# Adaptively modulated block with convolution, gating, two attentions, feed-forwards and pooling

A Trainium2 kernel in raw Bass, and a series of changes to it. Each change is traced through the code, then its result is given.

The kernel keeps the residual in SBUF and streams weight blocks through four RAW buffers. ACT and the DVE split most blocks into a high and a low float32r part, and the PE multiplies them into PS[0] and PS[1]. The att6 phase runs four iterations; each projects FQ, FK, VF and NQ, builds the fox bias from two CSEL matmuls, and then treats 32 attention items. Each item passes from the PE (qk) to the DVE (score), ACT (exp), the DVE (norm), the PE (turn), ACT (take) and the PE (pv), over eight SC slots, three PT slots and a few PSUM banks. Counting semaphores, raised by the producing instruction and awaited with counts computed from the iteration and the item, order the engines.

## The inputs

The reference program's inputs, by name, type and shape:

~~~text
x: float32 [1, 512, 1024]
c: float32 [1, 1024]
ada_w: float32 [1, 1024, 6144]
ada_b: float32 [1, 6144]
norm1_g: float32 [1, 1024]
w_in: float32 [1, 1024, 2048]
b_in: float32 [1, 2048]
a_ln_g: float32 [1, 512]
a_ln_b: float32 [1, 512]
a_spatial_w: float32 [1, 8, 128, 128]
a_spatial_b: float32 [1, 8, 128]
b_conv_w: float32 [1, 31, 512]
b_conv_b: float32 [1, 512]
b_gn_g: float32 [1, 512]
b_gn_b: float32 [1, 512]
out_norm_a_g: float32 [1, 512]
out_norm_b_g: float32 [1, 512]
w_out: float32 [1, 1024, 1024]
norm2_g: float32 [1, 1024]
w_ffn_in: float32 [1, 1024, 5632]
w_ffn_out: float32 [1, 2816, 1024]
ada_f_w: float32 [1024, 2048]
ada_f_b: float32 [2048]
norm_f_g: float32 [1024]
norm_g_2: float32 [2, 4, 1024]
attn_w_in_2: float32 [1, 1024, 2848]
fox_b_f_2: float32 [1, 8]
nsa_cmp_pe_2: float32 [1, 2, 32, 64]
nsa_cmp_w1_2: float32 [1, 2, 2048, 64]
nsa_cmp_w2_2: float32 [1, 2, 64, 64]
attn_w_out_2: float32 [1, 1024, 1024]
pool_w_2: float32 [1, 4, 256, 256]
pool_scale_2: float32 [1, 1024]
ffn_w_gate_2: float32 [2, 1024, 2816]
ffn_w_up_2: float32 [2, 1024, 2816]
ffn_w_down_2: float32 [2, 2816, 1024]
~~~

## The kernel

This version passes the check below. Parts that the changes do not touch are left out, as marked.

~~~python
from contextlib import ExitStack
import numpy as np
import concourse.bass as bass
from concourse import mybir
F32 = mybir.dt.float32
F32R = mybir.dt.float32r
ALU = mybir.AluOpType
ACT = mybir.ActivationFunctionType
P = 128
S = 512
D = 1024
C = D // P
TC = S // P
DA = D // 2
CA = DA // P
HA = 8
GB = 8
TAPS = 31
FF = 2816
CF = FF // P
KH = CF // 2
NH = 8
DH = 64
NCMP = (S // 16) - 1
CMPB = 32
DVE_TAPS = 8
EPS = 1e-6
NEG = -1e30
_SIZES = [("c", 8), ("ada_b", 64), ("norm1", 8), ("norm2", 8), ("normf", 8), ("b_in", 16), ("gn_g", 4),
          ("gn_b", 4), ("conv_b", 4), ("conv_w", 4 * TAPS), ("on_a", 4), ("on_b", 4), ("norm_g2", 64),
          ("pool_s", 8)]
COL = {}
# ... lines 33 to 36 left out
NVEC = _at
ADA_N = 8
ADA_A = 2 * C
ADA_B = (ADA_N - 2) * C
R_P1 = ADA_A // 4
G = {"w_out": 2, "ffi0": 11, "ffo0": 4, "att5": 2, "att6": 4, "att_out": 2, "ffi1": 11, "ffo1": 4,
# ... lines 43 to 50 left out
def build_program(nc, xT, vec, ada_w, w_in, w_out, ffi, ffo, ln_rows, ws, bs, att_w, att_out, bf, pe, w1, w2,
                  pool_w, f2i, f2o, outT):
    ctx = ExitStack()
    with ctx:
        def sb(name, shape, dt=F32):
            return ctx.enter_context(nc.sbuf_tensor(name, shape, dt))
        def sem(name):
            return ctx.enter_context(nc.semaphore(name))
        RAW = [sb(f"raw{i}", [P, KH * P]) for i in range(4)]
        WH = [sb(f"w_hi{i}", [P, KH * P], F32R) for i in range(2)]
        WL = [sb(f"w_lo{i}", [P, KH * P], F32R) for i in range(2)]
        X = sb("x_res", [P, C, S])
        HH = sb("h_hi", [P, C, S], F32R)
        HL = sb("h_lo", [P, C, S], F32R)
        TMP = sb("tmp", [P, 2, S])
        TMP2 = sb("tmp2", [P, 2, S])
        VEC = sb("vec_sb", [P, NVEC])
        MOD = sb("mod", [P, 64])
        GS = sb("gs", [P, 3, C])
        PG = sb("pool_gs", [P, C])
        CACT = sb("c_act", [P, C])
        IDN = sb("ident", [P, P])
        ONE = sb("ones", [P, P])
        STAT = sb("stat", [P, 16])
        NHALF = sb("nhalf", [P, 4])
        ACC = TMP2[:, 0, :]
        DG = TMP2[:, 1, :]
        LX, LA, LE, NG = TMP[0:NH, 0, :], TMP[0:NH, 1, :], TMP2[0:NH, 0, :], TMP2[0:3 * NH, 1, :]
        PS = [ctx.enter_context(nc.psum_tensor(f"bank{i}", [P, S], F32)) for i in range(8)]
        NS, RB = PS[6], PS[7]
        with ExitStack() as life:
            def lb(name, shape, dt=F32):
                return life.enter_context(nc.sbuf_tensor(name, shape, dt))
            U = lb("u_act", [P, CA, S])
            V = lb("v_act", [P, CA, S])
            Y = lb("y_pad", [P, CA, S + TAPS - 1])
            SIG = lb("sig", [P, S])
            CV = lb("conv", [P, CA, S])
            VT = lb("v_tok", [P, TC, DA])
            LNR = lb("ln_rows_sb", [P, 2, DA])
            WS = lb("ws_sb", [P, HA, P])
            BS = lb("bs_sb", [P, CA, P])
            YA = V
            GD = lb("gd", [P, P])
            GSEL = lb("gsel", [P, 2])
            SELG = lb("selg", [GB, CA, P])
            BN = lb("bn", [P, TC, 6])
            MV = lb("mv", [P, TC, 2])
            R32 = lb("r32", [P, 3, 32])
            AAC = lb("ada_acc", [P, ADA_N, D])
            AWB = lb("ada_w", [P, 4, D])
            R8 = SIG[0:GB, :]
        with ExitStack() as life:
            def lb2(name, shape, dt=F32):
                return life.enter_context(nc.sbuf_tensor(name, shape, dt))
            with ExitStack() as sub:
                W1B = sub.enter_context(nc.sbuf_tensor("w1b", [P, 2, CMPB, P], F32))
            AH = lb2("ao_hi", [P, C, S], F32R)
            AL = lb2("ao_lo", [P, C, S], F32R)
            W2B = lb2("w2b", [P, 2, P])
            PEB = lb2("peb", [P, 2, CMPB])
            BF = lb2("bf_sb", [NH, 1])
            LF = lb2("log_f_sum", [NH, S])
            CTK = lb2("c_tok", [P, TC, NH])
            GT = lb2("g_tok", [P, TC, 3 * NH])
            with ExitStack() as sub:
                KE = sub.enter_context(nc.sbuf_tensor("ke", [P, 2, NCMP, CMPB], F32))
            FB = lb2("fox_bias", [P, 2, 10 * P])
            G1 = lb2("g1", [P, 2, NCMP])
            KCF = lb2("kcf", [P, 2, NCMP])
            VCT = lb2("vct", [NCMP, P])
            KS = lb2("k_slc", [P, S])
            KW = lb2("k_win", [P, S])
            VF = lb2("vf", [P, S])
            VST = lb2("v_slc_tok", [P, TC, P])
            VWT = lb2("v_win_tok", [P, TC, P])
            FQ = lb2("fq", [P, S])
            FK = lb2("fk", [P, S])
            NQ = lb2("nq", [P, S])
            FVT = lb2("fv_tok", [P, TC, P])
            CSEL = lb2("c_sel", [NH, 2, S])
            DM = lb2("dist", [P, S])
            DC = lb2("dist_cmp", [P, TC, NCMP])
            CM = lb2("mask_cmp", [P, TC, NCMP])
            ALB = lb2("alibi", [P, 2, S])
            CLB = lb2("alibi_cmp", [P, 2, TC, NCMP])
            SL = lb2("slopes", [P, NH])
            CTS = lb2("c_tok_it", [P, TC, 2])
            GTS = lb2("g_it", [P, TC, 2, 4])
            SC = lb2("scores", [P, 8, S])
            PT = lb2("p_t", [P, 3, S])
            AST = lb2("att_stat", [P, 3, 32])
        with ExitStack() as life:
            def lb3(name, shape, dt=F32):
                return life.enter_context(nc.sbuf_tensor(name, shape, dt))
            FH = lb3("hid_hi", [P, CF, S], F32R)
            FL = lb3("hid_lo", [P, CF, S], F32R)
            M = lb3("m_out", [P, C, S])
        with ExitStack() as life:
            PUT = life.enter_context(nc.sbuf_tensor("pool_u", [P, C, S], F32))
            PCS = life.enter_context(nc.sbuf_tensor("pool_cs", [P, 2, S + 16], F32))
            PINV = life.enter_context(nc.sbuf_tensor("pool_inv", [P, 4, S], F32))
            PIN = life.enter_context(nc.sbuf_tensor("pool_in", [P, C, S], F32))
            PTM = life.enter_context(nc.sbuf_tensor("pool_tmp", [P, 2, S], F32))
# ... lines 155 to 180 left out
            def __init__(self, count, at, n_acc_):
                self.count = count
                self.sq, self.used, self.acc, self.t, self.hi, self.lo = at
                self.acc_end = at[2] + n_acc_
# ... lines 185 to 193 left out
        def split_hi(n, par, s, kc, rnd, first=False):
            nc.scalar.wait_ge(ld[s], 16 * (rnd + 1))
            if not first:
                nc.scalar.wait_ge(mm, n - 1)
            nc.scalar.activation(WH[par][:, 0:kc * P], RAW[s][:, 0:kc * P], ACT.Copy).then_inc(whi, 1)
        def split_lo(n, par, s, kc):
            nc.vector.wait_ge(whi, n + 1)
            nc.vector.tensor_tensor(WL[par][:, 0:kc * P], RAW[s][:, 0:kc * P],
                                    WH[par][:, 0:kc * P].bitcast(F32), ALU.subtract).then_inc(wlo, 1)
        def groups(eng, count, uniform, body):
            n = count if uniform else count - 1
            if n:
                with eng.Fori(0, n) as g:
                    body(g, False)
            if not uniform:
                body(count - 1, True)
        def follow(name):
            return {"w_out": (C, ROUND["ffi0"]), "ffi0": (KH, ROUND["ffo0"]), "ffo0": (C, ROUND["att5"]),
                    "att5": (C, ROUND["att6"]), "att6": (C, ROUND["att_out"]), "att_out": (C, ROUND["ffi1"]),
                    "ffi1": (KH, ROUND["ffo1"]), "ffo1": None, "ffi2": (KH, ROUND["ffo2"]), "ffo2": None}[name]
        def kc_of(name):
            return KH if name.startswith("ffo") else C
        def phase_splits(name, eng, step, evac):
            kc, nxt = kc_of(name), follow(name)
            uniform = nxt is not None and nxt[0] == kc
            def body(g, last):
                for t in range(4):
                    n = N0[name] + 4 * g + t
                    if t < 2:
                        step(n + 2, t % 2, t + 2, kc, ROUND[name] + g)
                    elif not last:
                        step(n + 2, t % 2, t - 2, kc, ROUND[name] + g + 1)
                    elif nxt is not None:
                        step(n + 2, t % 2, t - 2, nxt[0], nxt[1])
                    evac(g, t)
            groups(eng, G[name], uniform, body)
        def act_step(n, par, s, kc, rnd):
            split_hi(n, par, s, kc, rnd)
        def dve_step(n, par, s, kc, rnd):
            split_lo(n, par, s, kc)
# ... lines 234 to 244 left out
        def pe_phase(name, hi, lo, ready):
            with nc.tensor.Fori(0, G[name]) as g:
                for t in range(4):
                    nc.tensor.wait_ge(ev[t % 2], O0[name] // 2 + 2 * g + t // 2)
                    block(N0[name] + 4 * g + t, t % 2, C, hi, lo, 0, PS[t % 2], True, True,
                          ready if t == 0 else None)
# ... lines 251 to 258 left out
        def pe_sum(nj_):
            nc.tensor.wait_ge(n_acc, nj_.acc_end)
            for i in range(TC):
                m = nc.tensor.matmul(NS[:, i:i + 1], ACC[:, i * P:(i + 1) * P], ONE[:, 0:1], start=True, stop=True)
            m.then_inc(n_used, 1)
        def pe_bcast(nj_):
            nc.tensor.wait_ge(n_dg, nj_.count)
            nc.tensor.matmul(RB[:, :], ONE[:, :], DG, start=True, stop=True).then_inc(n_rb, 1)
        def dve_diag(nj_, width):
            nc.vector.wait_ge(n_used, nj_.used + 1)
            nc.vector.tensor_scalar(STAT[:, 0:4], NS[:, 0:4], 1.0 / width, EPS, ALU.mult, ALU.add).then_inc(n_ms, 1)
            nc.vector.wait_ge(n_rs, nj_.count)
            nc.vector.tensor_tensor(DG.rearrange("p (i t) -> p i t", i=TC),
# ... lines 272 to 274 left out
        def pool_rsqrt(nj_):
            nc.gpsimd.wait_ge(n_ms, nj_.count)
            nc.gpsimd.tensor_tensor(STAT[:, 4:8], STAT[:, 0:4], NHALF[:, 0:4], ALU.pow).then_inc(n_rs, 1)
        def sq_p1(k):
            return (U if k < CA else V)[:, k % CA, :]
        def sq_m(k):
            return M[:, k, :]
        def act_squares(nj_, K, src, ready, dst):
            for k in range(K):
                ready(k)
                nc.scalar.activation(dst(k), src(k), ACT.Square).then_inc(n_sq, 1)
        def pool_sum(nj_, K, sq):
            nc.gpsimd.wait_ge(n_sq, nj_.sq + 1)
            for k in range(1, K):
                nc.gpsimd.wait_ge(n_sq, nj_.sq + k + 1)
                if k > 1:
                    nc.gpsimd.wait_ge(n_acc, nj_.acc + k - 1)
                nc.gpsimd.tensor_tensor(ACC, sq(k), sq(0) if k == 1 else ACC, ALU.add).then_inc(n_acc, 1)
        def act_parts(nj_, K, k0=0, shift=None):
            for k in range(K):
# ... lines 295 to 297 left out
                else:
                    nc.scalar.activation(HH[:, k0 + k, :], TMP[:, k % 2, :], ACT.Identity,
                                         bias=shift(k)).then_inc(n_hi, 1)
        def dve_parts(nj_, K, src, gain, k0=0, shift=None):
            nc.vector.wait_ge(n_rb, nj_.count)
# ... lines 303 to 318 left out
        def vcol(name, k):
            return VEC[:, COL[name] + k:COL[name] + k + 1]
        def dve_clear_acc(nj_):
            nc.vector.memset(ACC, 0.0).then_inc(n_acc, 1)
        def dve_gated(nj_, name, m, b, gate0):
            cnt = O0[name] // 2
            nc.vector.wait_ge(mm, m[1])
            nc.vector.scalar_tensor_tensor(X[:, bass.ds(m[0], 1), :], PS[b][:, :].rearrange("p (a s) -> p a s", a=1),
                                           MOD[:, bass.ds(gate0 + m[0], 1)], X[:, bass.ds(m[0], 1), :],
                                           ALU.mult, ALU.add).then_inc(ev[b], 1)
            nc.vector.wait_ge(n_sq, nj_.sq + m[0] + 1)
            nc.vector.wait_ge(n_acc, nj_.acc + m[0] + 1)
            nc.vector.tensor_tensor(ACC, ACC, TMP[:, b, :], ALU.add).then_inc(n_acc, 1)
        def act_gated(nj_, name, m, b, half):
            nc.scalar.wait_ge(ev[b], O0[name] // 2 + half + 1)
            nc.scalar.activation(TMP[:, b:b + 1, :], X[:, bass.ds(m, 1), :], ACT.Square).then_inc(n_sq, 1)
        def act_m(nj_, name, m, b, done, gain, sqscale=None):
            nc.scalar.wait_ge(mm, done)
# ... lines 337 to 343 left out
        def dve_m(nj_, name, m, b, half):
            nc.vector.wait_ge(ev[b], O0[name] // 2 + half + 1)
            nc.vector.wait_ge(n_acc, nj_.acc + m + 1)
            nc.vector.tensor_tensor(ACC, ACC, TMP[:, b, :], ALU.add).then_inc(n_acc, 1)
        def dve_add_normed(nj_, xs):
            nc.vector.wait_ge(n_rb, nj_.count)
            def add(k):
                nc.vector.wait_ge(n_t, nj_.t + k + 1)
                nc.vector.tensor_tensor(X[:, k, :], X[:, k, :], TMP[:, k % 2, :], ALU.add).then_inc(xs, 1)
            for k in range(C):
                if k >= 2:
# ... lines 355 to 370 left out
        def dve_ffi(name, s, g, t):
            j, o = 2 * g + t // 2, O0[name] // 2 + 2 * g + t // 2
            if t % 2 == 1:
# ... lines 374 to 379 left out
                nc.vector.tensor_tensor(FL[:, bass.ds(j, 1), :], TMP2[:, t // 2:t // 2 + 1, :],
                                        FH[:, bass.ds(j, 1), :].bitcast(F32), ALU.subtract).then_inc(s["hid_lo"], 1)
        j1 = {k: sem("p1_" + k) for k in (
            "vt", "vtc", "bn", "bna", "msv", "rsv", "ln1", "ln", "conv", "gm", "xc", "sq", "var", "v32", "sd", "rc",
# ... lines 384 to 391 left out
        KIND = ("fox", "cmp", "slc", "win")
        def item(x):
            g, j = divmod(x, 4)
            i, half = divmod(g, 2)
            return KIND[j], i, half, (NCMP if j == 1 else (i + 1) * P)
        def foff(i):
            return (0, P, 3 * P, 6 * P)[i]
# ... lines 399 to 402 left out
            def load(s, src, width):
                sp.dma_start(RAW[s][:, 0:width], src).then_inc(ld[s], 16)
            def ada_block(i):
                return ada_w[bass.ds(i, 1), :, :].rearrange("a p n -> (a p) n")
# ... lines 407 to 413 left out
            def load_ada(i, src):
                sp.dma_start(AWB[:, i % 4, :], src).then_inc(ld_ada[i % 4], 16)
# ... lines 416 to 437 left out
            def stream(name, src, width, base=0, first=0):
                with sp.Fori(first, G[name]) as g:
                    for s in range(4):
                        sp.wait_ge(wlo, N0[name] + 4 * g + s - 3)
                        load(s, src[bass.ds(base + 4 * g + s, 1), :, :].rearrange("a p n -> (a p) n"), width)
# ... lines 443 to 463 left out
        def _(pool):
            cnt = [0]
            def chain(ins):
                cnt[0] += 1
                ins.then_inc(pool_chain, 1)
                pool.wait_ge(pool_chain, cnt[0])
# ... lines 470 to 490 left out
            with pool.Fori(0, ADA_N - 2) as j:
                acc = AAC[:, bass.ds(2 + j, 1), :].rearrange("p a n -> p (a n)")
                for k in range(C):
# ... lines 494 to 496 left out
                    pool.sem_inc(wait_held, 1)
                    pool.tensor_tensor(acc, AWB[:, k % 4, :], acc, ALU.add).then_inc(ada_used, 1)
            pool.wait_ge(ld_ws, 16)
            pool.affine_select(out=WS[:, :, :], in_=WS[:, :, :], compare_op=ALU.is_ge, fill=0.0, base=0,
# ... lines 501 to 557 left out
        def _(pe_):
            def ada_sums(j, bank, sem_, count):
                pe_.wait_ge(sem_, count)
                for k in range(C):
                    m = pe_.matmul(bank[:, C * j + k:C * j + k + 1], AAC[:, j, k * P:(k + 1) * P], ONE[:, 0:1],
                                   start=True, stop=True)
                m.then_inc(ada_sum, 1)
# ... lines 565 to 584 left out
            for c in range(CA):
                pe_.wait_ge(j1["conv"], TAPS * (c + 1))
                if c >= 2:
                    pe_.wait_ge(j1["xc"], c - 1)
                pe_.matmul(PS[4 + c % 2][:, :], GD[:, :], CV[:, c, :], start=True, stop=True).then_inc(j1["gm"], 1)
            for c in range(CA):
                pe_.wait_ge(j1["sq"], c + 1)
# ... lines 592 to 613 left out
            for c in range(CA):
                if c >= 2:
                    pe_.wait_ge(j1["gx"], c - 1)
                pe_.matmul(PS[4 + c % 2][:, :], SELG[:, c, :], R8[:, :], start=True, stop=True).then_inc(j1["gb"], 1)
            pe_sum(nj["na"])
            pe_bcast(nj["na"])
# ... lines 620 to 636 left out
            pe_bcast(nj["q0"])
            def lin(name, g, t, ready=None):
                pe_.wait_ge(ev[t % 2], O0[name] // 2 + 2 * g + t // 2)
                block(N0[name] + 4 * g + t, t % 2, C, HH, HL, 0, PS[t % 2], True, True, ready)
# ... lines 641 to 661 left out
            for kv in range(2):
                pe_.wait_ge(a5["g1"], kv + 1)
                pe_.matmul(PS[2 + kv][:, 64:64 + NCMP], W2B[:, kv, :], G1[:, kv, :], start=True,
                           stop=True).then_inc(a5["kc2"], 1)
            def v_turn(dst, bank, wait_for, cnt, done, src):
                pe_.wait_ge(wait_for, cnt)
                for i in range(TC):
                    m = pe_.transpose(bank[:, i * P:(i + 1) * P], src[:, i * P:(i + 1) * P], IDN[:, :])
                m.then_inc(done, 1)
            pe_.wait_ge(a5["ctc"], 2)
            v_turn(VST, PS[4], ev[1], O0["att5"] // 2 + 3, a5["vt"], VF)
            lin("att5", 1, 2)
            lin("att5", 1, 3)
            pe_.wait_ge(a5["kcf"], 2)
            pe_.transpose(PS[2][0:NCMP, P:2 * P], KCF[:, 1, :], IDN[:, :]).then_inc(a5["vct"], 1)
            v_turn(VWT, PS[5], ev[1], O0["att5"] // 2 + 4, a5["vt"], VF)
            with pe_.Fori(0, 4) as it:
                for t in range(4):
                    lin("att6", it, t)
                for half in range(2):
                    pe_.wait_ge(a6["csel"], 2 * it + half + 1)
                    pe_.matmul(PS[2 + half][:, :], ONE[0:NH, :], CSEL[:, half, :], start=True,
                               stop=True).then_inc(a6["cb"], 1)
                pe_.wait_ge(ev[0], O0["att6"] // 2 + 2 * it + 2)
                for i in range(TC):
                    m = pe_.transpose(PS[4][:, i * P:(i + 1) * P], VF[:, i * P:(i + 1) * P], IDN[:, :])
                m.then_inc(a6["fvt"], 1)
                pe_.wait_ge(ev[1], O0["att6"] // 2 + 2 * it + 2)
                pe_.wait_ge(a6["fbm"], 8 * it + 8)
                def qk(x):
                    kind, i, half, L = item(x)
                    if x >= 2:
                        pe_.wait_ge(a6["sc"], 32 * it + x - 1)
                    q = slice(64 * half, 64 * half + 64)
                    lhs = (FQ if kind == "fox" else NQ)[q, i * P:(i + 1) * P]
                    rhs = {"fox": FK[q, 0:L], "cmp": KCF[q, 0, :], "slc": KS[q, 0:L], "win": KW[q, 0:L]}[kind]
                    pe_.matmul(PS[2 + x % 2][:, 0:L], lhs, rhs, start=True, stop=True).then_inc(a6["qk"], 1)
                def turn(x):
                    kind, i, half, L = item(x)
                    pe_.wait_ge(a6["nm"], 32 * it + x + 1)
                    if x >= 2:
                        pe_.wait_ge(a6["pt"], 32 * it + x - 1)
                    elif x == 0:
                        pe_.wait_ge(a6["fvc"], it + 1)
                    bank = PS[4 + x % 2]
                    if kind == "cmp":
                        m = pe_.transpose(bank[0:NCMP, 0:P], SC[:, x % 8, 0:NCMP], IDN[:, :])
                    else:
                        for j in range(i + 1):
                            m = pe_.transpose(bank[:, j * P:(j + 1) * P], SC[:, x % 8, j * P:(j + 1) * P], IDN[:, :])
                    m.then_inc(a6["tr"], 1)
                def pv(x):
                    kind, i, half, L = item(x)
                    pe_.wait_ge(a6["pt"], 32 * it + x + 1)
                    q = slice(64 * half, 64 * half + 64)
                    bank = PS[6] if kind == "fox" else PS[7]
                    dst = bank[q, i * P:(i + 1) * P]
                    if kind == "cmp":
                        m = pe_.matmul(dst, VCT[:, q], PT[0:NCMP, x % 3, 0:P], start=True, stop=False,
                                       skip_group_check=True)
                    else:
                        vt = {"fox": FVT, "slc": VST, "win": VWT}[kind]
                        for j in range(i + 1):
                            m = pe_.matmul(dst, vt[:, j, q], PT[:, x % 3, j * P:(j + 1) * P],
                                           start=(kind == "fox" and j == 0),
                                           stop=(kind != "slc" and j == i), skip_group_check=True)
                    m.then_inc(a6["pv"], 1)
                for g in range(9):
                    a, b = 4 * g, 4 * g - 4
                    if g < 8:
                        qk(a)
                        qk(a + 1)
                    if g > 0:
                        turn(b)
                    if g < 8:
                        qk(a + 2)
                    if g > 0:
                        turn(b + 1)
                        pv(b)
                    if g < 8:
                        qk(a + 3)
                    if g > 0:
                        turn(b + 2)
                        pv(b + 1)
                        turn(b + 3)
                        pv(b + 2)
                        pv(b + 3)
            with pe_.Fori(0, G["att_out"]) as g:
                for t in range(4):
                    if t == 0:
                        pe_.wait_ge(a6["ol"], 8)
                    pe_.wait_ge(ev[t % 2], O0["att_out"] // 2 + 2 * g + t // 2)
                    block(N0["att_out"] + 4 * g + t, t % 2, C, AH, AL, 0, PS[t % 2], True, True)
            pe_sum(nj["r1"])
            pe_bcast(nj["r1"])
# ... lines 757 to 785 left out
        def _(act):
# ... lines 787 to 793 left out
            for n in range(16):
# ... lines 795 to 800 left out
                if n < 8:
                    if n % 2:
                        if c >= 1:
                            act.wait_ge(ev[0], c + 1)
                        act.activation(SIG[:, :], PS[1][:, :], ACT.Sigmoid, bias=vcol("b_in", n)).then_inc(ev[1], 1)
                elif n < 12:
                    act.activation(V[:, n - 8, :], PS[b][:, :], ACT.Gelu, bias=vcol("b_in", n)).then_inc(ev[b], 1)
                else:
                    act.activation(U[:, n - 12, :], PS[b][:, :], ACT.Gelu, bias=vcol("b_in", n)).then_inc(ev[b], 1)
                for i in range(3 * n, 3 * n + 3):
                    act.wait_ge(ld_ada[i % 4], 16 * (i // 4 + 1))
# ... lines 812 to 841 left out
            def evac5(g, t):
                act.wait_ge(mm, N0["att5"] + 4 * g + t + 1)
                bank, b = PS[t % 2], t % 2
                if (g, t) == (0, 0):
                    act.wait_ge(ld_att, 16 * 7)
                    act.activation(LX, bank[0:NH, :], ACT.Identity, bias=BF[:, 0:1]).then_inc(ev[b], 1)
                    act.wait_ge(a5["abs"], 1)
                    act.activation(LE, LA, ACT.Exp, scale=-1.0).then_inc(a5["ex"], 1)
                    act.wait_ge(a5["ex"], 1)
                    act.activation(LA, LE, ACT.Ln, bias=1.0).then_inc(a5["lnx"], 1)
                elif (g, t) == (0, 1):
                    act.activation(NG, bank[0:3 * NH, :], ACT.Sigmoid).then_inc(ev[b], 1)
                elif (g, t) == (1, 0):
                    act.activation(KS[:, :], bank[:, :], ACT.Copy).then_inc(ev[b], 1)
                elif (g, t) == (1, 1):
                    act.activation(VF[:, :], bank[:, :], ACT.Copy).then_inc(ev[b], 1)
                    for kv in range(2):
                        act.wait_ge(a5["hc"], kv + 1)
                        act.activation(G1[:, kv, :], PS[2 + kv][:, 0:NCMP], ACT.Gelu_apprx_tanh).then_inc(a5["g1"], 1)
                    for kv in range(2):
                        act.wait_ge(a5["kc2"], kv + 1)
                        act.activation(KCF[:, kv, :], PS[2 + kv][:, 64:64 + NCMP], ACT.Copy).then_inc(a5["kcf"], 1)
                    act.wait_ge(a5["vt"], 1)
                    act.activation(VST[:, :, :], PS[4][:, :].rearrange("p (a b) -> p a b", a=TC), ACT.Copy).then_inc(a5["vtc"], 1)
                elif (g, t) == (1, 2):
                    act.activation(KW[:, :], bank[:, :], ACT.Copy).then_inc(ev[b], 1)
                elif (g, t) == (1, 3):
                    act.activation(VF[:, :], bank[:, :], ACT.Copy).then_inc(ev[b], 1)
                    act.wait_ge(a5["vct"], 1)
                    act.activation(VCT[:, :], PS[2][0:NCMP, P:2 * P], ACT.Copy).then_inc(a5["vctc"], 1)
                    act.wait_ge(a5["vt"], 2)
                    act.activation(VWT[:, :, :], PS[5][:, :].rearrange("p (a b) -> p a b", a=TC), ACT.Copy).then_inc(a5["vtc"], 1)
            for g in range(2):
                for t in range(4):
                    split_hi(N0["att5"] + 4 * g + t + 2, t % 2, (t + 2) % 4, C, ROUND["att5"] + g + (t >= 2))
                    evac5(g, t)
            def heads(it):
                for half in range(2):
                    act.wait_ge(a6["cb"], 2 * it + half + 1)
                    for i in range(TC):
                        act.activation(FB[:, half, foff(i):foff(i) + (i + 1) * P], PS[2 + half][:, 0:(i + 1) * P],
                                       ACT.Identity, bias=CTS[:, i, half:half + 1], scale=-1.0).then_inc(a6["fb"], 1)
                act.wait_ge(a6["fvt"], it + 1)
                act.activation(FVT[:, :, :], PS[4][:, :].rearrange("p (a b) -> p a b", a=TC), ACT.Copy).then_inc(a6["fvc"], 1)
                def exp(x):
                    kind, i, half, L = item(x)
                    act.wait_ge(a6["sc"], 32 * it + x + 1)
                    if kind == "cmp":
                        act.activation(SC[:, x % 8, 0:L], SC[:, x % 8, 0:L], ACT.Exp, scale=-1.0,
                                       bias=AST[:, 0, x:x + 1]).then_inc(a6["ex"], 1)
                    else:
                        act.activation(SC[:, x % 8, 0:L], SC[:, x % 8, 0:L], ACT.Exp, scale=-1.0,
                                       bias=AST[:, 0, x:x + 1], accum_out=AST[:, 1, x:x + 1]).then_inc(a6["ex"], 1)
                def take(x):
                    kind, i, half, L = item(x)
                    act.wait_ge(a6["tr"], 32 * it + x + 1)
                    if x >= 3:
                        act.wait_ge(a6["pv"], 32 * it + x - 2)
                    if kind == "cmp":
                        act.activation(PT[0:NCMP, x % 3, 0:P], PS[4 + x % 2][0:NCMP, 0:P], ACT.Copy).then_inc(a6["pt"], 1)
                    else:
                        act.activation(PT[:, x % 3, 0:L], PS[4 + x % 2][:, 0:L], ACT.Copy).then_inc(a6["pt"], 1)
                for g in range(9):
                    for j in range(4):
                        if g < 8:
                            exp(4 * g + j)
                        if g > 0:
                            take(4 * g - 4 + j)
                act.wait_ge(a6["pv"], 32 * it + 32)
                act.activation(AH[:, bass.ds(it, 1), :], PS[6][:, :].rearrange("p (a s) -> p a s", a=1),
                               ACT.Copy).then_inc(a6["oh"], 1)
                act.activation(AH[:, bass.ds(it + 4, 1), :], PS[7][:, :].rearrange("p (a s) -> p a s", a=1),
                               ACT.Copy).then_inc(a6["oh"], 1)
            def evac6(g, t):
                act.wait_ge(mm, N0["att6"] + 4 * g + t + 1)
                bank, b = PS[t % 2], t % 2
                dst = (FQ, FK, VF, NQ)[t]
                act.activation(dst[:, :], bank[:, :], ACT.Copy, scale=(1.0, 0.125)[t in (0, 3)]).then_inc(ev[b], 1)
                if t == 3:
                    heads(g)
            phase_splits("att6", act, act_step, evac6)
            def m_phase(name, r, norm_col):
                if name.startswith("ffo"):
                    phase_splits(name, act, act_step, lambda g, t: act_m(
                        nj[r], name, 2 * g + t // 2, t // 2, N0[name] + 4 * g + t + 1,
                        VEC[:, bass.ds(COL["norm_g2"] + norm_col + 2 * g + t // 2, 1)]) if t % 2 else None)
                else:
                    phase_splits(name, act, act_step, lambda g, t: act_m(
                        nj[r], name, 4 * g + t, t % 2, N0[name] + 4 * g + t + 1,
                        VEC[:, bass.ds(COL["norm_g2"] + norm_col + 4 * g + t, 1)]))
            m_phase("att_out", "r1", 8)
            act_squares(nj["q1"], C, lambda k: X[:, k, :], lambda k: act.wait_ge(xs[1], k + 1), sq_m)
# ... lines 934 to 953 left out
        def _(dve):
# ... lines 955 to 957 left out
            for i in range(ADA_A):
# ... lines 959 to 962 left out
                dve.scalar_tensor_tensor(AAC[:, j, :], RAW[i % 4][:, 0:D], CACT[:, k:k + 1], AAC[:, j, :], ALU.mult,
                                         ALU.add).then_inc(raw_used, 1)
                if i == ADA_A - 4:
                    dve.wait_ge(const_ready, 1)
# ... lines 967 to 969 left out
            dve.wait_ge(ada_sum, 2)
            dve.tensor_tensor(MOD[:, 0:16], PS[5][:, 0:16], VEC[:, COL["ada_b"]:COL["ada_b"] + 16], ALU.add).then_inc(mod_ready, 1)
            dve.wait_ge(mod_ready, 2)
            def gain(slot, scale0, norm):
                return dve.scalar_tensor_tensor(GS[:, slot, :], MOD[:, scale0:scale0 + C], 1.0,
                                                VEC[:, COL[norm]:COL[norm] + C], ALU.add, ALU.mult)
# ... lines 976 to 990 left out
            for n in range(16):
# ... lines 992 to 995 left out
                if n < 8 and n % 2:
# ... lines 997 to 999 left out
                    dve.scalar_tensor_tensor(Y[:, c, TAPS - 1:], PS[0][:, :], vcol("b_in", n - 1), SIG[:, :],
                                             ALU.add, ALU.mult).then_inc(ev[0], 1)
                    dve.wait_ge(ev[0], c + 2)
                if n >= 1:
# ... lines 1004 to 1014 left out
            dve.wait_ge(j1["bna"], TC)
            dve.tensor_scalar(STAT[:, 8:12], MV[:, :, 1], EPS, None, ALU.add).then_inc(j1["msv"], 1)
            for c in range(CA):
                dve.wait_ge(j1["gm"], c + 1)
# ... lines 1019 to 1024 left out
            for i in range(TC):
                dve.wait_ge(j1["ln1"], i + 1)
                dve.scalar_tensor_tensor(VT[:, i, :], VT[:, i, :], STAT[:, 12 + i:13 + i], LNR[:, 1, :], ALU.mult,
                                         ALU.add).then_inc(j1["ln"], 1)
            dve.wait_ge(j1["var"], CA)
            dve.tensor_scalar(R32[:, 0, :], NS[:, 0:32], EPS, None, ALU.add).then_inc(j1["v32"], 1)
            dve.wait_ge(j1["sd"], 1)
            dve.reciprocal(R32[:, 2, :], R32[:, 1, :]).then_inc(j1["rc"], 1)
            dve.wait_ge(ada_sum, ADA_N)
            dve.tensor_tensor(MOD[:, 16:64], PS[0][:, 16:64], VEC[:, COL["ada_b"] + 16:COL["ada_b"] + 64], ALU.add).then_inc(mod_ready, 1)
            dve.tensor_tensor(PG[:, :], VEC[:, COL["pool_s"]:COL["pool_s"] + C],
                              VEC[:, COL["norm_g2"] + 40:COL["norm_g2"] + 48], ALU.mult).then_inc(mod_ready, 1)
# ... lines 1037 to 1042 left out
            for c in range(CA):
                dve.wait_ge(j1["sp"], c + 1)
                dve.tensor_tensor(YA[:, c, :].rearrange("p (i t) -> p i t", i=TC),
                                  PS[2 + c % 2][:, :].rearrange("p (i t) -> p i t", i=TC),
                                  BS[:, c:c + 1, :].to_broadcast([P, TC, P]), ALU.add).then_inc(j1["ya1"], 1)
                dve.wait_ge(j1["ya1"], c + 1)
                dve.tensor_tensor(YA[:, c, :], YA[:, c, :], U[:, c, :], ALU.mult).then_inc(j1["ya"], 1)
# ... lines 1050 to 1070 left out
            for k in range(C):
# ... lines 1072 to 1075 left out
                dve.wait_ge(n_t, nj["nf"].t + k + 1)
                dve.tensor_scalar(X[:, k, :], TMP[:, k % 2, :], MOD[:, 48 + k:49 + k], None, ALU.add).then_inc(xs[0], 1)
            dve_diag(nj["q0"], D)
            dve.wait_ge(xs[0], C)
            dve_parts(nj["q0"], C, lambda k: X[:, k, :], lambda k: vcol("norm_g2", k))
            def evac5(g, t):
                done_n = N0["att5"] + 4 * g + t + 1
                if (g, t) == (0, 0):
                    dve.wait_ge(ev[0], O0["att5"] // 2 + 1)
                    dve.scalar_tensor_tensor(LA, LX, -1.0, LX, ALU.mult, ALU.max).then_inc(a5["abs"], 1)
                    dve.memset(LF[:, :], 1.0).then_inc(a5["lf"], 1)
                    dve.wait_ge(a5["lnx"], 1)
                    dve.scalar_tensor_tensor(LE, LX, 0.0, LA, ALU.min, ALU.subtract).then_inc(a5["lf"], 1)
                    dve.wait_ge(a5["lf"], 2)
                    dve.tensor_tensor_scan(LF[:, :], ONES_ROW, LE, 0.0, ALU.mult, ALU.add).then_inc(a5["cs"], 1)
                elif t in (2, 3) and g == 0:
                    kv = t - 2
                    dve.wait_ge(mm, done_n)
                    dve.wait_ge(ld_att, 16 * 7)
                    src = PS[t % 2][:, :].rearrange("p (n j) -> p n j", j=16)
                    pe_v = PEB[:, kv:kv + 1, :]
                    dve.tensor_tensor(KE[:, kv, :, 0:16], src[:, 0:NCMP, :], pe_v[:, :, 0:16].to_broadcast([P, NCMP, 16]),
                                      ALU.add)
                    dve.tensor_tensor(KE[:, kv, :, 16:32], src[:, 1:NCMP + 1, :],
                                      pe_v[:, :, 16:32].to_broadcast([P, NCMP, 16]), ALU.add).then_inc(ev[t % 2], 1)
                    if kv == 0:
                        dve.wait_ge(a5["ct"], 1)
                        dve.tensor_copy(CTK[:, :, :], PS[4][:, :].rearrange("p (i t) -> p i t", i=TC)[:, :, 0:NH]).then_inc(a5["ctc"], 1)
                        dve.wait_ge(a5["ngt"], 1)
                        dve.tensor_copy(GT[:, :, :], PS[5][:, :].rearrange("p (i t) -> p i t", i=TC)[:, :, 0:3 * NH]).then_inc(a5["ctc"], 1)
            ONES_ROW = ONE[0:NH, 0:1].to_broadcast([NH, S])
# ... lines 1107 to 1113 left out
            def heads(it):
                def score(x):
                    kind, i, half, L = item(x)
                    dve.wait_ge(a6["qk"], 32 * it + x + 1)
                    if x == 0:
                        dve.wait_ge(a6["fbm"], 8 * it + 8)
                    if x >= 8:
                        dve.wait_ge(a6["tr"], 32 * it + x - 7)
                    bias = {"fox": FB[:, half, foff(i):foff(i) + L] if kind == "fox" else None,
                            "cmp": CLB[:, half, i, :]}.get(kind, ALB[:, half, S - L:S])
                    dve.sem_inc(wait_held, 1)
                    dve.tensor_tensor_reduce(SC[:, x % 8, 0:L], PS[2 + x % 2][:, 0:L], bias, -1.0, 3.0e38, ALU.add,
                                             ALU.min, AST[:, 0, x:x + 1]).then_inc(a6["sc"], 1)
                def stats(g):
                    x = 4 * g + 1
                    dve.wait_ge(a6["ex"], 32 * it + x + 1)
                    i = item(x)[1]
                    dve.tensor_tensor_reduce(SC[:, x % 8, 0:NCMP], SC[:, x % 8, 0:NCMP], CM[:, i, :], 1.0, 0.0,
                                             ALU.mult, ALU.add, AST[:, 1, x:x + 1]).then_inc(a6["cm"], 1)
                    dve.wait_ge(a6["ex"], 32 * it + 4 * g + 4)
                    dve.wait_ge(a6["cm"], 8 * it + g + 1)
                    cols = slice(4 * g, 4 * g + 4)
                    dve.tensor_scalar(AST[:, 1, cols], AST[:, 1, cols], 1e-30, None, ALU.max).then_inc(a6["mx"], 1)
                    dve.wait_ge(a6["mx"], 8 * it + g + 1)
                    dve.reciprocal(AST[:, 2, cols], AST[:, 1, cols]).then_inc(a6["rc"], 1)
                    dve.wait_ge(a6["rc"], 8 * it + g + 1)
                def norm(x):
                    kind, i, half, L = item(x)
                    sc = SC[:, x % 8, 0:L]
                    dve.tensor_scalar(sc, sc, AST[:, 2, x:x + 1], GTS[:, i, half, x % 4:x % 4 + 1], ALU.mult,
                                      ALU.mult).then_inc(a6["nm"], 1)
                for g in range(9):
                    for j in range(4):
                        if g < 8:
                            score(4 * g + j)
                        if g > 0:
                            if j == 0:
                                stats(g - 1)
                            norm(4 * g - 4 + j)
                for b in range(2):
                    dve.wait_ge(a6["oh"], 2 * it + b + 1)
                    dve.tensor_tensor(AL[:, bass.ds(it + 4 * b, 1), :], PS[6 + b][:, :].rearrange("p (a s) -> p a s", a=1),
                                      AH[:, bass.ds(it + 4 * b, 1), :].bitcast(F32), ALU.subtract).then_inc(a6["ol"], 1)
            def evac6(g, t):
                if t == 0:
                    for half in range(2):
                        h = 2 * g + half
                        dve.tensor_scalar(CSEL[:, half, :], LF[:, :], IDN[0:NH, bass.ds(h, 1)], None, ALU.mult).then_inc(a6["csel"], 1)
                    dve.tensor_copy(CTS[:, :, :], CTK[:, :, bass.ds(2 * g, 2)]).then_inc(a6["stg"], 1)
                    for half in range(2):
                        h = g + 4 * half
                        dve.tensor_copy(GTS[:, :, half, 1:4], GT[:, :, bass.ds(3 * h, 3)]).then_inc(a6["stg"], 1)
                        dve.tensor_scalar(ALB[:, half, :], DM[:, :], SL[:, bass.ds(h, 1)], None, ALU.mult).then_inc(a6["stg"], 1)
                        dve.tensor_scalar(CLB[:, half, :, :], DC[:, :, :], SL[:, bass.ds(h, 1)], None, ALU.mult).then_inc(a6["stg"], 1)
                    dve.wait_ge(a6["stg"], 7 * g + 7)
                if t == 3:
                    heads(g)
            phase_splits("att6", dve, dve_step, evac6)
            def m_phase(name, r):
                dve_clear_acc(nj[r])
                if name.startswith("ffo"):
                    phase_splits(name, dve, dve_step, lambda g, t: dve_m(nj[r], name, 2 * g + t // 2, t // 2, g) if t % 2 else None)
                else:
                    phase_splits(name, dve, dve_step, lambda g, t: dve_m(nj[r], name, 4 * g + t, t % 2, 2 * g + t // 2))
# ... lines 1178 to 1198 left out
            for k in range(C):
# ... lines 1200 to 1203 left out
                dve.tensor_tensor_scan(PCS[:, k % 2, 16:], ONE[:, 0:1].to_broadcast([P, S]), PUT[:, k, :], 0.0,
                                       ALU.mult, ALU.add).then_inc(p10["cs"], 1)
                dve.wait_ge(p10["cs"], k + 1)
                dve.tensor_tensor(PTM[:, k % 2, :], PCS[:, k % 2, 16:], PCS[:, k % 2, 16 - w:16 - w + S], ALU.subtract).then_inc(p10["e"], 1)
# ... lines 1208 to 1228 left out
def _blocks(w):
    k, m = w.shape
    return w.reshape(k // P, P, m // P, P).transpose(2, 1, 0, 3).reshape(m // P, P, k)
def _down(w):
    return w.reshape(2, KH, P, C, P).transpose(3, 0, 2, 1, 4).reshape(2 * C, P, KH * P)
def _cols(v):
    return v.reshape(-1, P).T
# ... lines 1236 to 1275 left out
def kernel(**inputs):
# ... lines 1277 to 1280 left out
    args = [nc.dram_tensor(k, v.shape, mybir.dt.from_np(v.dtype), kind="ExternalInput").ap()
            for k, v in arrays.items()]
    out = nc.dram_tensor("out_T", (P, C, S), F32, kind="ExternalOutput").ap()
# ... lines 1284 to 1288 left out
~~~

## The check

Each version is built for the chip and then run in the instruction-level simulator with its race detector on. The run must end, and the outputs must be finite and agree with the reference within bounds. A version can fail by a data race (a PSUM bank conflict among them), a semaphore race, a deadlock, NaN or inf, wrong values, a read of memory that it has not written, or a refusal by the build. The simulator fills memory that was never written with NaN and refuses most reads of bytes that still belong to an earlier tile.

## Change 1, to the kernel above

~~~diff
--- before.py
+++ after.py
@@ -690,12 +690,12 @@
                 pe_.wait_ge(a6["fbm"], 8 * it + 8)
                 def qk(x):
                     kind, i, half, L = item(x)
-                    if x >= 2:
-                        pe_.wait_ge(a6["sc"], 32 * it + x - 1)
+                    if x >= 4:
+                        pe_.wait_ge(a6["sc"], 32 * it + x - 3)
                     q = slice(64 * half, 64 * half + 64)
                     lhs = (FQ if kind == "fox" else NQ)[q, i * P:(i + 1) * P]
                     rhs = {"fox": FK[q, 0:L], "cmp": KCF[q, 0, :], "slc": KS[q, 0:L], "win": KW[q, 0:L]}[kind]
-                    pe_.matmul(PS[2 + x % 2][:, 0:L], lhs, rhs, start=True, stop=True).then_inc(a6["qk"], 1)
+                    pe_.matmul(PS[x % 4][:, 0:L], lhs, rhs, start=True, stop=True).then_inc(a6["qk"], 1)
                 def turn(x):
                     kind, i, half, L = item(x)
                     pe_.wait_ge(a6["nm"], 32 * it + x + 1)
@@ -729,18 +729,12 @@
                 for g in range(9):
                     a, b = 4 * g, 4 * g - 4
                     if g < 8:
-                        qk(a)
-                        qk(a + 1)
+                        for x in range(a, a + 4):
+                            qk(x)
                     if g > 0:
                         turn(b)
-                    if g < 8:
-                        qk(a + 2)
-                    if g > 0:
                         turn(b + 1)
                         pv(b)
-                    if g < 8:
-                        qk(a + 3)
-                    if g > 0:
                         turn(b + 2)
                         pv(b + 1)
                         turn(b + 3)
@@ -875,12 +869,13 @@
                 for t in range(4):
                     split_hi(N0["att5"] + 4 * g + t + 2, t % 2, (t + 2) % 4, C, ROUND["att5"] + g + (t >= 2))
                     evac5(g, t)
-            def heads(it):
+            def fox_bias(it):
                 for half in range(2):
                     act.wait_ge(a6["cb"], 2 * it + half + 1)
                     for i in range(TC):
                         act.activation(FB[:, half, foff(i):foff(i) + (i + 1) * P], PS[2 + half][:, 0:(i + 1) * P],
                                        ACT.Identity, bias=CTS[:, i, half:half + 1], scale=-1.0).then_inc(a6["fb"], 1)
+            def heads(it):
                 act.wait_ge(a6["fvt"], it + 1)
                 act.activation(FVT[:, :, :], PS[4][:, :].rearrange("p (a b) -> p a b", a=TC), ACT.Copy).then_inc(a6["fvc"], 1)
                 def exp(x):
@@ -917,6 +912,8 @@
                 bank, b = PS[t % 2], t % 2
                 dst = (FQ, FK, VF, NQ)[t]
                 act.activation(dst[:, :], bank[:, :], ACT.Copy, scale=(1.0, 0.125)[t in (0, 3)]).then_inc(ev[b], 1)
+                if t == 1:
+                    fox_bias(g)
                 if t == 3:
                     heads(g)
             phase_splits("att6", act, act_step, evac6)
@@ -1122,7 +1119,7 @@
                     bias = {"fox": FB[:, half, foff(i):foff(i) + L] if kind == "fox" else None,
                             "cmp": CLB[:, half, i, :]}.get(kind, ALB[:, half, S - L:S])
                     dve.sem_inc(wait_held, 1)
-                    dve.tensor_tensor_reduce(SC[:, x % 8, 0:L], PS[2 + x % 2][:, 0:L], bias, -1.0, 3.0e38, ALU.add,
+                    dve.tensor_tensor_reduce(SC[:, x % 8, 0:L], PS[x % 4][:, 0:L], bias, -1.0, 3.0e38, ALU.add,
                                              ALU.min, AST[:, 0, x:x + 1]).then_inc(a6["sc"], 1)
                 def stats(g):
                     x = 4 * g + 1
@@ -1143,23 +1140,26 @@
                     dve.tensor_scalar(sc, sc, AST[:, 2, x:x + 1], GTS[:, i, half, x % 4:x % 4 + 1], ALU.mult,
                                       ALU.mult).then_inc(a6["nm"], 1)
                 for g in range(9):
-                    for j in range(4):
+                    a, b = 4 * g, 4 * g - 4
+                    if g > 0:
+                        stats(g - 1)
+                    for j in (0, 2):
+                        if g > 0:
+                            norm(b + j)
+                            norm(b + j + 1)
                         if g < 8:
-                            score(4 * g + j)
-                        if g > 0:
-                            if j == 0:
-                                stats(g - 1)
-                            norm(4 * g - 4 + j)
+                            score(a + j)
+                            score(a + j + 1)
                 for b in range(2):
                     dve.wait_ge(a6["oh"], 2 * it + b + 1)
                     dve.tensor_tensor(AL[:, bass.ds(it + 4 * b, 1), :], PS[6 + b][:, :].rearrange("p (a s) -> p a s", a=1),
                                       AH[:, bass.ds(it + 4 * b, 1), :].bitcast(F32), ALU.subtract).then_inc(a6["ol"], 1)
             def evac6(g, t):
                 if t == 0:
+                    dve.tensor_copy(CTS[:, :, :], CTK[:, :, bass.ds(2 * g, 2)]).then_inc(a6["stg"], 1)
                     for half in range(2):
                         h = 2 * g + half
                         dve.tensor_scalar(CSEL[:, half, :], LF[:, :], IDN[0:NH, bass.ds(h, 1)], None, ALU.mult).then_inc(a6["csel"], 1)
-                    dve.tensor_copy(CTS[:, :, :], CTK[:, :, bass.ds(2 * g, 2)]).then_inc(a6["stg"], 1)
                     for half in range(2):
                         h = g + 4 * half
                         dve.tensor_copy(GTS[:, :, half, 1:4], GT[:, :, bass.ds(3 * h, 3)]).then_inc(a6["stg"], 1)
~~~

Attention scores now rotate over PS[0] to PS[3] with qk issued four at a time, the DVE's norm and score calls are regrouped in pairs, fox_bias moves to t == 1 of the ACT's evac6, and the CTS copy precedes CSEL. Two things are to be checked: whether every wait on a6["cb"] in fox_bias can be met, and whether each PS[x % 4] bank is free before qk writes it.

The PE issues four `lin` calls before the CSEL matmuls. Those for t == 2 and t == 3 wait for one new count each on `ev[0]` and `ev[1]`. ACT's copies at t == 0 and t == 1 raise these before `fox_bias(g)`, and both blocks' `split_hi` stand there too. The DVE raises `a6["csel"]` twice at t == 0, behind the CTS copy. Both `a6["cb"]` counts arrive, with CTS written.

For x below 4 the PE has waited until `ev[0]` and `ev[1]` count both copies of this iteration, so PS[0] and PS[1] are empty. ACT's t == 3 copy raises the last count behind its eight FB reads of PS[2] and PS[3] on a strict FIFO queue (the Trainium skill, PSUM — Partial Sum Buffer). From x = 4, `32 * it + x - 3` scores include score(x - 4), the same bank's reader.

Across iterations, stats(7) needs all 32 exps, each behind its score, and turn(31) needs norm(31). The next `lin` finds every bank read. The regrouped DVE calls close no cycle: in group g no wait on another engine needs a `norm` or `score` beyond group g - 1.

Verdict: it passes the check.

Result: the version passed the check.

## Change 2, on top of change 1

~~~diff
--- before.py
+++ after.py
@@ -676,12 +676,14 @@
             pe_.transpose(PS[2][0:NCMP, P:2 * P], KCF[:, 1, :], IDN[:, :]).then_inc(a5["vct"], 1)
             v_turn(VWT, PS[5], ev[1], O0["att5"] // 2 + 4, a5["vt"], VF)
             with pe_.Fori(0, 4) as it:
-                for t in range(4):
-                    lin("att6", it, t)
+                lin("att6", it, 0)
+                lin("att6", it, 1)
                 for half in range(2):
                     pe_.wait_ge(a6["csel"], 2 * it + half + 1)
                     pe_.matmul(PS[2 + half][:, :], ONE[0:NH, :], CSEL[:, half, :], start=True,
                                stop=True).then_inc(a6["cb"], 1)
+                lin("att6", it, 2)
+                lin("att6", it, 3)
                 pe_.wait_ge(ev[0], O0["att6"] // 2 + 2 * it + 2)
                 for i in range(TC):
                     m = pe_.transpose(PS[4][:, i * P:(i + 1) * P], VF[:, i * P:(i + 1) * P], IDN[:, :])
@@ -1119,7 +1121,7 @@
                     bias = {"fox": FB[:, half, foff(i):foff(i) + L] if kind == "fox" else None,
                             "cmp": CLB[:, half, i, :]}.get(kind, ALB[:, half, S - L:S])
                     dve.sem_inc(wait_held, 1)
-                    dve.tensor_tensor_reduce(SC[:, x % 8, 0:L], PS[x % 4][:, 0:L], bias, -1.0, 3.0e38, ALU.add,
+                    dve.tensor_tensor_reduce(SC[:, x % 8, 0:L], PS[2 + x % 2][:, 0:L], bias, -1.0, 3.0e38, ALU.add,
                                              ALU.min, AST[:, 0, x:x + 1]).then_inc(a6["sc"], 1)
                 def stats(g):
                     x = 4 * g + 1
~~~

The PE's two CSEL matmuls move between the second and third lin calls of att6, and score takes its PSUM operand from PS[2 + x % 2]. Two things are to be checked: whether the bank score reads for each x is the bank qk wrote for that x, and whether the CSEL matmuls can get a6["csel"] without needing a later lin.

`qk` writes `PS[x % 4]`, so items 0, 1, 2, 3 go to PS[0], PS[1], PS[2], PS[3]. `score` reads `PS[2 + x % 2]`, which gives PS[2], PS[3], PS[2], PS[3]. In group 0 the PE issues all four qk calls in a row, and `if x >= 4` spares them any wait on `a6["sc"]`. score(0) waits for `a6["qk"]` at `32 * it + 1`, which covers qk(0) alone. It then reads PS[2] while qk(2) may be writing PS[2], and no wait orders the two. The Trainium skill, PSUM — Partial Sum Buffer, states that two engines on one bank and quadrant collide without arbitration.

`a6["csel"]` is raised at the DVE's t == 0, behind a `split_lo` whose `split_hi` waits for `mm` at the block of `lin("att6", it, 0)`. The CSEL matmuls need no later `lin`.

The mismatched bank also gives items with x % 4 of 0 or 1 a foreign product. The race is met first, at the read itself, because values are compared only after the run.

Verdict: it fails with a data race.

Result: the version failed with a data race.

~~~text
PsumBankConflict: PSUM bank conflict (core 0): DVE READ(bank2) and the earlier PE WRITE(bank2) both use PSUM bank 2, partitions 0-31, and nothing orders them: the earlier instruction is PE instruction #2710 and engine DVE is only synchronized with PE instructions through #2708. Two engines may not access one 2048-byte PSUM bank within the same 32-partition quadrant at the same time, reads included and whether or not their bytes overlap (here partitions 0-127 on PE and 0-127 on DVE): the bank is one single-ported RAM per partition and the hardware does not arbitrate. On trn2 the NEFF runs to completion and NRT reports TRAINIUM_NC_ERROR_TYPE_PSUM_COLLISION (NRT_EXEC_COMPLETED_WITH_ERR, code 1004), a colliding read can return corrupted data and a colliding Activation or DVE write is mostly dropped; measured for every pairing of a PE write, an Activation read or write and a DVE read or write in one block, clean across quadrants and across banks. Order the two with a semaphore wait, or put them on different banks. (neuron-cc's scheduler fences such pairs, in a pass concourse does not run; Tile serializes the accesses to each PSUM bank.)
[cut]
~~~

## Change 3, on top of change 1

~~~diff
--- before.py
+++ after.py
@@ -676,12 +676,14 @@
             pe_.transpose(PS[2][0:NCMP, P:2 * P], KCF[:, 1, :], IDN[:, :]).then_inc(a5["vct"], 1)
             v_turn(VWT, PS[5], ev[1], O0["att5"] // 2 + 4, a5["vt"], VF)
             with pe_.Fori(0, 4) as it:
-                for t in range(4):
-                    lin("att6", it, t)
+                lin("att6", it, 0)
+                lin("att6", it, 1)
                 for half in range(2):
                     pe_.wait_ge(a6["csel"], 2 * it + half + 1)
                     pe_.matmul(PS[2 + half][:, :], ONE[0:NH, :], CSEL[:, half, :], start=True,
                                stop=True).then_inc(a6["cb"], 1)
+                lin("att6", it, 2)
+                lin("att6", it, 3)
                 pe_.wait_ge(ev[0], O0["att6"] // 2 + 2 * it + 2)
                 for i in range(TC):
                     m = pe_.transpose(PS[4][:, i * P:(i + 1) * P], VF[:, i * P:(i + 1) * P], IDN[:, :])
~~~

The PE's two CSEL matmuls, which write PS[2] and PS[3], move from after all four att6 lin calls to between the second and third. Two things are to be checked: whether the waits among the PE, fox_bias and the DVE's evac6 form no cycle, and whether all earlier readers of PS[2] and PS[3] have finished when the matmuls write them.

With n0 the block of t == 0, the DVE raises `a6["csel"]` after `split_lo` of n0 + 2. That needs ACT's `split_hi` of n0 + 2, which waits for `mm` at n0 + 1, so for `lin` 0 alone. `fox_bias` follows ACT's copies at t == 0 and t == 1 and its `split_hi` of n0 + 2 and n0 + 3; these wait for `lin` 0 and 1. It then waits for `a6["cb"]`, from matmuls that now precede `lin` 2. `lin` 2 and 3 need the `ev` counts of those two copies. Every wait points to earlier work, so no cycle forms.

At it = 0 ACT's VCT copy in `evac5` is the last reader of PS[2], and the KCF copy ahead of it the last of PS[3]. Both stand before that `split_hi` on ACT's strict FIFO queue, and `whi`, `split_lo` and `a6["csel"]` carry the order to the PE.

Later, scores read PS[2] and PS[3]. The previous stats(7) waits for 32 exps, each after its score, and norm(31) releases turn(31) before the next `lin`. The banks are free.

Verdict: it passes the check.

Result: the version passed the check.

## Change 4, on top of change 3

~~~diff
--- before.py
+++ after.py
@@ -1142,16 +1142,13 @@
                     dve.tensor_scalar(sc, sc, AST[:, 2, x:x + 1], GTS[:, i, half, x % 4:x % 4 + 1], ALU.mult,
                                       ALU.mult).then_inc(a6["nm"], 1)
                 for g in range(9):
-                    a, b = 4 * g, 4 * g - 4
-                    if g > 0:
-                        stats(g - 1)
-                    for j in (0, 2):
+                    for j in range(4):
+                        if g < 8:
+                            score(4 * g + j)
                         if g > 0:
-                            norm(b + j)
-                            norm(b + j + 1)
-                        if g < 8:
-                            score(a + j)
-                            score(a + j + 1)
+                            if j == 0:
+                                stats(g - 1)
+                            norm(4 * g - 4 + j)
                 for b in range(2):
                     dve.wait_ge(a6["oh"], 2 * it + b + 1)
                     dve.tensor_tensor(AL[:, bass.ds(it + 4 * b, 1), :], PS[6 + b][:, :].rearrange("p (a s) -> p a s", a=1),
~~~

The DVE's loop in heads returns to alternating one score with one norm, with stats(g - 1) placed after the group's first score, while the PE still issues four qk calls together. Two things are to be checked: whether score's wait on a6["tr"] depends only on norm calls already issued, and whether stats can get a6["ex"] from exp calls that need no later DVE work.

For x = 4g + j, `score` waits for `a6["tr"]` at `32 * it + x - 7`, which is turn(x - 8). The PE issues that in group g - 1 once `a6["nm"]` counts norm(x - 8), and the DVE issues that norm in its own group g - 1. turn(x - 8) also needs take(x - 10), and the PE may first pass pv(x - 10). The newest take involved is take(4g - 7), behind exp(4g - 3), whose score is again in group g - 1. The qk calls of PE group g - 1 need scores of group g - 2. Those of group g need scores of group g - 1 and follow pv(4g - 5), whose take(4g - 5) needs norm(4g - 5) and, through exp(4g - 1), score(4g - 1), both of group g - 1. Every norm involved has been issued.

stats(g - 1) waits for `a6["ex"]` up to `32 * it + 4g`, that is exp(4g - 1). On ACT it follows take(4g - 6), which needs turn(4g - 6) and so norm(4g - 6); its own score is score(4g - 1). Both DVE calls belong to group g - 1, ahead of score(4g).

score(4g) fills the SC half that stats(g - 1) and norm(4g - 4) to norm(4g - 1) do not use, and its wait on `a6["tr"]` frees its slot, so the early score overwrites nothing still needed.

Verdict: it passes the check.

Result: the version passed the check.

## Change 5, on top of change 3

~~~diff
--- before.py
+++ after.py
@@ -731,12 +731,18 @@
                 for g in range(9):
                     a, b = 4 * g, 4 * g - 4
                     if g < 8:
-                        for x in range(a, a + 4):
-                            qk(x)
+                        qk(a)
+                        qk(a + 1)
                     if g > 0:
                         turn(b)
+                    if g < 8:
+                        qk(a + 2)
+                    if g > 0:
                         turn(b + 1)
                         pv(b)
+                    if g < 8:
+                        qk(a + 3)
+                    if g > 0:
                         turn(b + 2)
                         pv(b + 1)
                         turn(b + 3)
~~~

The PE's loop again interleaves the third and fourth qk of a group with turn and pv of the previous group, while the DVE keeps its paired norm and score order. Two things are to be checked: whether pv(b) can get a6["pt"] before qk(a + 3) is issued, and whether qk's wait on a6["sc"] still protects each PS[x % 4] bank until score has read it.

In group g, with a = 4g and b = a - 4, pv(b) waits for `a6["pt"]` from take(b). take(b) needs turn(b), already issued, pv(b - 3) of the group before, and exp(a) ahead of it on ACT. exp(a) needs score(a), which the DVE issues after stats(g - 1), norm(b) and norm(b + 1). score(a) needs qk(a) and turn(a - 8), both earlier on the PE. stats(g - 1) needs exp(b + 3), whose score used qk(b + 3) of the group before. turn(b + 1) needs norm(b + 1) and take(b - 1). qk(a + 3) appears in none of these.

The qk calls still run in rising x. From x = 4 the wait at `32 * it + x - 3` counts score(x - 4), which read the same `PS[x % 4]`. score(x) waits for qk count `32 * it + x + 1`, and matmuls complete in program order (the Trainium skill, PSUM — Partial Sum Buffer). The first four qk calls follow the `ev[0]` and `ev[1]` waits, raised by ACT behind its FB reads. Each bank is read before it is rewritten.

Verdict: it passes the check.

Result: the version passed the check.
